# A change to a kernel

A Trainium2 kernel in raw Bass. Each change is traced through the code before it is run; then its result is given, and at the end why.

## The inputs

From the reference program:

~~~python
D_MODEL = 1024
BATCH = 1
SEQ = 256
DEPTH = 2
CHUNK = 64
EPS = 1e-6
POOL_WINDOWS = (2, 4, 8, 16)
POOL_GROUP = D_MODEL // 4
POOL_WIDTH = 4 * POOL_GROUP
SGU_LEN = 128
SGU_HEAD_DIM = 128
SGU_WIDTH = D_MODEL
SGU_HEADS = SGU_WIDTH // SGU_HEAD_DIM
GLA_HEADS = 4
GLA_KW = D_MODEL // 2
GLA_VW = D_MODEL
GLA_DK = GLA_KW // GLA_HEADS
GLA_DV = GLA_VW // GLA_HEADS
GLA_RANK = 16
GLA_TAU = 16.0
SB_HEAD_DIM = 128
SB_WIDTH = D_MODEL
SB_HEADS = SB_WIDTH // SB_HEAD_DIM
SB_QBLOCK = 128
EVEN_SIZES = (POOL_WIDTH, SGU_WIDTH, SGU_WIDTH, POOL_WIDTH + SGU_WIDTH)
ODD_SIZES = (GLA_KW, GLA_KW, GLA_VW, GLA_RANK, SB_WIDTH, SB_WIDTH, SB_WIDTH, GLA_VW + SB_WIDTH)
EVEN_IN = sum(EVEN_SIZES)
ODD_IN = sum(ODD_SIZES)
EVEN_MIX = POOL_WIDTH + SGU_WIDTH
ODD_MIX = GLA_VW + SB_WIDTH
N_EVEN = (DEPTH + 1) // 2
N_ODD = DEPTH // 2
DEPTH_2 = 1
MIX_WIDTH = D_MODEL
D_CONV = MIX_WIDTH // 2
D_SSM = MIX_WIDTH - D_CONV
CONV_HEAD_DIM = 64
CONV_HEADS = D_CONV // CONV_HEAD_DIM
def setup_inputs(seed=0):
    out = dict(first_inputs(seed))
    for name, value in second_inputs(seed + 1).items():
        if name != "x":
            out[name + "_2"] = value
    return out
def setup_inputs(seed=0):
    import zlib
    import numpy as np
    out = dict(_drawn_inputs(seed))
    spreads = {}
    factors = {'pool_scale': 4.191,
     'sgu_norm_g': 8.0,
     'sgu_b': 3.499,
     'gla_gate_b': 8.0,
     'gla_norm_g': 8.0,
     'ffn1_norm_2': 7.069,
     'lambda_re_2': 64.0,
     'lambda_im_2': 22.832,
     'log_dt_2': 26.8,
     'ssm_b_re_2': 32.608,
     'ssm_b_im_2': 33.008,
     'ssm_c_re_2': 34.808,
     'ssm_c_im_2': 32.248,
     'glu_b_2': 28.426,
     'out_norm_conv_2': 27.477,
     'out_norm_ssm_2': 24.925,
     'ffn2_norm_2': 8.0}
    for name, (base, spread) in spreads.items():
        noise = np.random.default_rng([zlib.crc32(name.encode()), seed]).standard_normal(out[name].shape)
        drawn = base * np.exp(spread * noise) if base else spread * noise
        out[name] = __import__('jax').numpy.asarray(drawn.astype(out[name].dtype))
    for name, factor in factors.items():
        out[name] = (out[name] * factor).astype(out[name].dtype)
    return out
~~~

## The kernel

This version passes the check below. Parts that the changes do not touch are left out, as marked.

~~~python
from contextlib import ExitStack
import numpy as np
import concourse.bass as bass
from concourse import mybir
F32 = mybir.dt.float32
F32R = mybir.dt.float32r
U32 = mybir.dt.uint32
I32 = mybir.dt.int32
ALU = mybir.AluOpType
ACT = mybir.ActivationFunctionType
MUL, ADD, SUB, MAX, MIN = ALU.mult, ALU.add, ALU.subtract, ALU.max, ALU.min
P = 128
T = 256
D = 1024
EPS = 1e-6
# ... lines 16 to 23 left out
WORDS = 20496
# ... lines 25 to 50 left out
    def wait_ge(self, sem, value):
        if value > self.seen.get(sem.name, 0):
            self.seen[sem.name] = value
            self.e.wait_ge(sem, value)
    def step(self, ins):
        ins.then_inc(self.steps, 1)
        self.n += 1
        return self.steps, self.n
# ... lines 59 to 76 left out
def unit_list(I):
# ... lines 78 to 105 left out
    at = len(units)
# ... lines 107 to 119 left out
    at = len(units)
# ... lines 121 to 124 left out
    for j in range(8):
        cols(f"og{j}", ow, 5136 + 256 * j)
# ... lines 127 to 131 left out
    for j in range(8):
        rows(f"oo{j}", I["odd_out_w"][0], 256 * j)
    weave(ada(a1, 2, 3) + ada(a2, 0, 4), at)
    units.insert(len(units) - 2, units.pop())
    at = len(units)
    ffn("f1", I["ffn1_w_gate_2"][0], I["ffn1_w_up_2"][0], I["ffn1_w_down_2"][0])
# ... lines 138 to 141 left out
    cols("glu", I["glu_w_2"][0], 0, 512, 4)
    for j in range(4):
        rows(f"wo{j}", I["w_out_2"][0], 256 * j)
    at = len(units)
    ffn("f2", I["ffn2_w_gate_2"][0], I["ffn2_w_up_2"][0], I["ffn2_w_down_2"][0])
# ... lines 147 to 149 left out
    at = {}
# ... lines 151 to 189 left out
def build(nc, I, out):
    ctx = ExitStack()
    with ctx:
        def sb(name, shape, dt=F32):
            return ctx.enter_context(nc.sbuf_tensor(name, shape, dt))
        def sem(name):
            return ctx.enter_context(nc.semaphore(name))
# ... lines 197 to 207 left out
        SQT = sb("SQT", [P, 8, T])
        RS = sb("RS", [P, 64])
# ... lines 210 to 215 left out
        AR = sb("AR", [P, WORDS])
        pacc = ctx.enter_context(nc.psum_tensor("pacc", [P, 8, T], F32))
        pw = [ctx.enter_context(nc.psum_tensor(f"pw{i}", [P, 512], F32)) for i in range(4)]
        def ar(off, n):
            return AR[:, off:off + n]
# ... lines 221 to 224 left out
        ident = cst[:, C_ID:C_ID + P]
        ones = cst[:, C_ONE:C_ONE + P]
# ... lines 227 to 232 left out
        packs = [[("c", I["c"], 8), ("cond", I["cond_2"], 8)],
                 [("norm_g", I["norm_g"], 16), ("ada_b", I["ada_b"], 48),
                  ("pool_scale", I["pool_scale"], 8), ("sgu_norm_g", I["sgu_norm_g"], 8),
                  ("final_g", I["final_g"], 8), ("gla_gate_b", I["gla_gate_b"], 4),
                  ("gla_norm_g", I["gla_norm_g"], 8)],
                 [("b_mod", I["b_mod_2"], 72), ("ffn1_norm", I["ffn1_norm_2"], 8), ("mix_norm", I["mix_norm_2"], 8),
                  ("conv_w", I["conv_w_2"], 12), ("ssm_d", I["ssm_d_2"], 4), ("glu_b", I["glu_b_2"], 4),
                  ("out_norm_conv", I["out_norm_conv_2"], 4), ("out_norm_ssm", I["out_norm_ssm_2"], 4),
                  ("ffn2_norm", I["ffn2_norm_2"], 8)],
                 [("final_norm", I["final_norm_2"], 8), ("lam_re", I["lambda_re_2"], 16),
                  ("lam_im", I["lambda_im_2"], 16)]]
        VR = v3(AR[:, 0:4 * P], 4)
        rows, pack_n = {}, []
        for pk in packs:
            r = 0
            for name, src, n in pk:
# ... lines 249 to 253 left out
        def pack_loads(dma_start, a, s):
            r = 0
            for name, src, n in packs[a]:
                flat = src
# ... lines 258 to 262 left out
        units = unit_list(I)
# ... lines 264 to 281 left out
        d_sguw, d_sgub, d_glr, d_glw = sem("d_sguw"), sem("d_sgub"), sem("d_glr"), sem("d_glw")
        d_ssm = [sem(f"d_ssm{i}") for i in range(4)]
        s_dr = sem("s_dr")
        s_hi = sem("s_hi")
        s_lo = sem("s_lo")
        s_use = sem("s_use")
        s_ada = sem("s_ada")
# ... lines 289 to 294 stand in the diff
        s_x2 = sem("s_x2")
        s_fill = sem("s_fill")
        s_bank = [sem(f"s_bank{i}") for i in range(4)]
        s_sil = sem("s_sil")
        s_lam = sem("s_lam")
        s_rr = sem("s_rr")
        s_grh, s_grl = sem("s_grh"), sem("s_grl")
        s_sq = sem("s_sq")
        s_sqr = sem("s_sqr")
        s_r = sem("s_r")
# ... lines 305 to 321 left out
        s_dab, s_dmin, s_dln, s_dla = sem("s_dab"), sem("s_dmin"), sem("s_dln"), sem("s_dla")
# ... lines 323 to 343 left out
        s_ge, s_gelu = sem("s_ge"), sem("s_gelu")
        s_nb, s_gt, s_glu, s_nrm = sem("s_nb"), sem("s_gt"), sem("s_glu"), sem("s_nrm")
        s_fx = sem("s_fx")
        s_o = sem("s_o")
        s_out = [sem(f"s_out{i}") for i in range(4)]
        def used(name, half=1):
            return s_use, 2 * index[name] + half + 1
# ... lines 351 to 357 stand in the diff
        SIL, sil_e = PC[:, 16:32], PC[:, 32:48]
        DTC, GS, EBL, HG, NGB = PC[:, 0:16], PC[:, 48:56], PC[:, 32:48], PC[:, 32:40], PC[:, 40:44]
        FG2 = RS[:, 16:32].rearrange("p (k e) -> p k e", e=2)
        fg = col("final_g", 0, 8)
        ACC2 = ar(14720, 1024)
        GT = v3(ar(0, 4096), 16)
        VV, UU = v3(ar(4096, 2048), 2), v3(ar(6144, 2048), 8)
        AP_, S1, S2 = v3(ar(8192, 2176), 8), v3(ar(10368, 2176), 8), v3(ar(12544, 2176), 8)
        YP = v3(ar(14720, 2048), 8)
        TMP = [ar(17792, 512), ar(18304, 512)]
        GV, SV_ = v3(ar(4096, 2048), 2), v3(ar(10240, 2048), 2)
# ... lines 369 to 375 stand in the diff
        ST = v3(GK, 4)
        KE, QS = (x.rearrange("p (h n) -> p h n", h=4)[:, :, 0:P] for x in (T1, T0))
        EBH = EBL.rearrange("p (h c) -> p h c", c=4)
        YC = v3(ar(16384, 2048), 8)
        SBE = [ar(18432 + 768 * i, 384) for i in range(2)]
        SBP = [ar(18432 + 768 * i + 384, 384) for i in range(2)]
        COS, SIN, MK = (v3(ar(2048 + 1024 * i, 1024), 16) for i in range(3))
# ... lines 383 to 416 left out
        L_EVEN, L_ODD, L_F1, L_MIX, L_F2 = range(5)
        LAST_H = [None, "eg3", "sk3", "f1u10", "wb1"]
        X_FIN = {L_EVEN: 0, L_ODD: 8, L_F1: 24, L_MIX: 32, L_F2: 40}
        SQ_FIN = {L_EVEN: 0, L_ODD: 16, L_F1: 24, L_MIX: 40, L_F2: 48}
        OUTS = {L_EVEN: "eo", L_ODD: "oo", L_F1: "f1d", L_MIX: "wo", L_F2: "f2d"}
        TAIL = {L_EVEN: "eo7", L_ODD: "oo7", L_F1: "f1d10", L_MIX: "wo3", L_F2: "f2d10"}
# ... lines 423 to 438 left out
        full, gone, place = {}, {"ada0": (s_mod, 1), "ada1": (s_mod, 3)}, {}
        block = ctx.enter_context(nc.Block())
        @block.tensor
        def _(eng):
# ... lines 443 to 447 left out
            def open_(name, until=None, hold=False):
                b = order.pop(0)
                if not hold:
                    order.append(b)
                for mark in bank_free[b]:
                    p.wait_ge(*mark)
                if until is None:
                    bank_n[b] += 1
                    until = (s_bank[b], bank_n[b])
                bank_free[b] = until if isinstance(until, list) else [until]
                gone[name] = bank_free[b][0]
                place[name] = b
                return pw[b]
            def back(name):
                order.append(place[name])
            def close(ins, *names):
                ins.then_inc(s_fill, 1)
                fill_n[0] += 1
                for name in names:
                    full[name] = (s_fill, fill_n[0])
            def mm(o, a, b, start=True, stop=True):
                return eng.matmul(o, a, b, start=start, stop=stop, skip_group_check=True)
            def mm3(o, a, b, start, stop):
                mm(o, a[0], b[0], start, False)
                mm(o, a[0], b[1], False, False)
                return mm(o, a[1], b[0], False, stop)
            def warm(n, name):
                pb = open_(name, (s_fill, fill_n[0] + 1))
                for _ in range(n):
                    last = mm(pb[:, 0:P], ident, ones)
                close(last, name)
            def ada(key):
                for what, c in plan.get(key, ()):
                    if what == "sum":
                        pb = open_(f"ada{c}", (s_chk, c - 1), True)
                        p.wait_ge(*ada_done(8 * c + 7))
                        for j in range(4):
                            last = mm(v3(pb[32 * j:32 * j + 32, 0:T], 8), ones[:, 0:32],
                                      v3(ACC[:, :], 8)[:, :, 32 * j:32 * j + 32])
                        close(last, f"ada{c}")
                    elif what == "add":
                        back(f"ada{c}")
# ... lines 490 to 499 left out
            def hpair(L, k, sl=slice(0, T)):
                p.wait_ge(s_hl, 8 * L + k + 1)
                return hh[:, k, sl], hl[:, k, sl]
            def cols_T(L, name, until=None):
                k, a = unit(name)
                pb = open_(name, until)
                for half in range(2):
                    H, Lo = piece(2 * k + half, a)
                    for kk in range(4):
                        for m in range(2):
                            sl = slice(m * P, m * P + P)
                            last = mm3(pb[:, m * T:m * T + T], (H[:, kk, sl], Lo[:, kk, sl]),
                                       hpair(L, 4 * half + kk), half == 0 and kk == 0 and m == 0,
                                       half == 1 and kk == 3)
                    last.then_inc(s_use, 1)
                full[name] = used(name)
            def cols_N(L, name):
                k, a = unit(name)
                pb = open_(name)
                for half in range(2):
                    H, Lo = piece(2 * k + half, a)
                    for kk in range(4):
                        for m in range(2):
                            last = mm3(pb[:, m * T:m * T + T], hpair(L, 4 * half + kk, slice(m * P, m * P + P)),
# ... lines 524 to 527 left out
            def stats(pb, w, i, at, first, stop):
                p.wait_ge(s_sq, at + 1)
                n = pb.shape[1] // 2
                for m in range(2):
                    last = mm(pb[:, n * m:n * m + n], SQT[:, i, m * P:m * P + P], w, first and m == 0, stop)
                last.then_inc(s_sqr, 1)
            def spread(name, c, z, until=None, hold=False):
                pb = open_(name, until, hold)
                p.wait_ge(s_r, z)
                for m in range(2):
                    last = mm(pb[:, m * P:m * P + P], RS[:, c + m:c + m + 1].to_broadcast([P, P]), ident)
                close(last, name)
            def out_rows(L, name, i, first, last_, tail=None, mid=None):
# ... lines 541 to 544 left out
                def product(W, h, n):
                    sl = slice(n * P, n * P + P)
# ... lines 547 to 567 left out
            def finish(L, weights=None):
                st = {}
                def sums(q):
                    for k in (2 * q, 2 * q + 1):
                        w = ones if weights is None else weights[:, k, :].unsqueeze(2).to_broadcast([P, 2, 64])
                        stats(st["pb"][:, 0:256], w, k, SQ_FIN[L] + k, k == 0, k == 7)
                def tail(q):
                    if q == 0:
                        st["pb"] = open_(f"fin{L}", None, True)
                    if q >= 2:
                        sums(q - 2)
                    if q == 3:
                        sums(2)
                        sums(3)
                        full[f"fin{L}"] = (s_sqr, SQ_FIN[L] + 8)
                return tail
            def norm_mod(L, z):
                ada("tail " + TAIL[L - 1])
                back(f"fin{L - 1}")
# ... lines 587 to 590 left out
                back(f"r{L}")
            n0, n1, n2, n3 = pack_n
            def ada_half(m):
# ... lines 594 to 596 left out
                for j in range(8):
                    last = mm(pacc[:, j, c * P:c * P + P], slot(g)[:, j * P:j * P + P],
                              SIL[:, m % 8:m % 8 + 1].to_broadcast([P, P]), m == 1 and j % 2 == 0, False)
                last.then_inc(s_adp, 1)
            def ada_sum(c, js, name):
                for j in js:
                    last = mm(pacc[:, j, c * P:c * P + P], (ACC, ACC2)[c][:, j * P:j * P + P], ones, False, True)
                close(last, name)
            p.wait_ge(d_id, 16)
            p.wait_ge(d_vec[0], n_vec[0])
            pb = open_("vc0")
            close(eng.transpose(pb[:, 0:n0], VR[0:n0, 0, :], ident[0:n0, 0:n0]), "vc0")
            ada_half(1)
            ada_half(3)
            def turn(x, name):
                for q in range(4):
                    pb = open_(f"{name}{q}")
                    for kk in range(2):
                        for m in range(2):
                            last = eng.transpose(pb[:, kk * T + m * P:kk * T + m * P + P],
                                                 x[:, m, (2 * q + kk) * P:(2 * q + kk) * P + P], ident)
                    close(last, f"{name}{q}")
            p.wait_ge(d_x, 16)
            turn(XN, "xt")
            pb = open_("vc1")
            c0 = 0
            for i, n in ((1, n1), (2, n2), (3, n3)):
                p.wait_ge(d_vec[i], n_vec[i])
                last = eng.transpose(pb[:, c0:c0 + n], VR[0:n, i, :], ident[0:n, 0:n])
                c0 += n
            close(last, "vc1")
# ... lines 628 to 633 left out
            pb = open_("dt")
            p.wait_ge(s_lam, 1)
            close(eng.transpose(pb[:, 0:16], DTR, ident[0:16, 0:16]), "dt")
# ... lines 637 to 647 left out
            for q in range(2):
                pb = open_(f"sw{q}")
                for m in range(4):
                    last = eng.transpose(pb[:, m * P:m * P + P], swR[:, 4 * q + m, :], ident)
                close(last, f"sw{q}")
            for j in range(4):
                cols_T(L_EVEN, f"a{j}")
            for j in range(4):
                cols_T(L_EVEN, f"u{j}")
            p.wait_ge(s_vh, 2)
            p.wait_ge(s_swt, 1)
            for q in range(4):
                pb = open_(f"z{q}")
                for m in range(2):
                    h = 2 * q + m
                    for n in range(2):
                        last = mm(pb[:, m * T + n * P:m * T + n * P + P], VV[:, n, h * P:h * P + P], swT[:, h, :])
                close(last, f"z{q}")
            for j in EORD:
                if j == 0:
                    k, a = unit("pool")
                    for g in range(4):
# ... lines 670 to 672 left out
                        pb = open_(f"pool{g}")
# ... lines 674 to 678 left out
                        if g % 2 == 0:
                            close(last, f"pool{g}")
# ... lines 681 to 684 left out
                cols_T(L_EVEN, f"eg{j}")
            for j in range(8):
                out_rows(L_EVEN, f"eo{j}", Y_EVEN + j, j == 0, j == 7, finish(L_EVEN) if j == 7 else None)
            norm_mod(L_ODD, 2)
            cols_T(L_ODD, "qk0")
            pb = open_("gl")
            p.wait_ge(s_grl, 1)
            for k in range(8):
                last = mm3(pb[0:16, 0:T], (GRH[:, k, :], GRL[:, k, :]), hpair(L_ODD, k), k == 0, k == 7)
# ... lines 694 to 706 stand in the diff
                cols_N(L_ODD, f"gv{j}")
            p.wait_ge(s_kqe, 3)
            for blk in range(2):
                pb = open_(f"at{blk}")
                for h in range(4):
                    t0 = h * T + blk * P
                    mm(pb[:, h * P:h * P + P], T2[:, t0:t0 + P], GQ[:, t0:t0 + P])
                    last = mm(pb[0:64, h * P + 64:h * P + P], T3[:, t0:t0 + 64], GQ[:, t0 + 64:t0 + P])
                close(last, f"at{blk}")
            gates = iter(range(8))
            cols_T(L_ODD, f"og{next(gates)}")
            p.wait_ge(s_kea, 1)
            p.wait_ge(s_ked, 1)
            pb = open_("kt")
            for h in range(4):
                last = eng.transpose(pb[:, h * P:h * P + P], KE[:, h, :], ident)
            close(last, "kt")
            cols_T(L_ODD, f"og{next(gates)}")
            p.wait_ge(*gone["kt"])
            p.wait_ge(*gone["gv3"])
            for q in range(2):
                pb = open_(f"st{q}", (s_st, 2 * q + 2))
                for m in range(2):
                    h = 2 * q + m
                    last = mm(pb[:, m * T:m * T + T], KT[:, h, :], GV[:, 0, h * T:h * T + T])
                close(last, f"st{q}")
            cols_T(L_ODD, f"og{next(gates)}")
# ... lines 734 to 737 left out
            for h in range(4):
                pb = open_(f"yc{h}")
                for v in range(2):
                    vs = slice(h * T + v * P, h * T + v * P + P)
                    for blk in range(2):
                        mm(pb[:, v * T + blk * P:v * T + blk * P + P], GV[:, blk, vs], AT[:, blk, h, :],
                           v == 0 and blk == 0, blk == 0)
                    last = mm(pb[:, v * T + P:v * T + T], ST[:, h, v * P:v * P + P], QS[:, h, :], False, True)
                close(last, f"yc{h}")
# ... lines 747 to 763 stand in the diff
            def scores(h):
                pb = open_(f"sc{h}", None, True)
                mm(pb[:, 0:256], SK_[:, h, 0:128], SQ_[:, h, :])
                close(mm(pb[:, 256:384], SK_[:, h, 128:256], SQ_[:, h, 128:256], False, True), f"sc{h}")
            def weights(h):
                pb, sp = pw[place[f"sc{h}"]], SBP[h % 2]
                p.wait_ge(s_spm, 2 * h + 2)
                mm(pb[:, 0:256], negU, sp[:, 0:256], False, False)
                mm(pb[:, 128:256], negones, sp[:, 256:384], False, False)
                close(mm(pb[:, 256:384], negU, sp[:, 256:384], False, True), f"sw_{h}")
                back(f"sc{h}")
            def outs(h, pb):
                o, w = pb[:, (h % 2) * T:(h % 2) * T + T], SBE[h % 2]
                p.wait_ge(s_wm, 2 * h + 2)
                mm(o, SV_[:, 0, h * P:h * P + P], w[:, 0:256], h % 2 == 0, False)
                mm(o[:, 128:256], SV_[:, 1, h * P:h * P + P], w[:, 256:384], False, True).then_inc(s_sbo, 1)
            cols_T(L_ODD, "sq0")
            cols_T(L_ODD, "sk0")
            p.wait_ge(*gone["sv3"])
            for q in range(4):
# ... lines 784 to 787 left out
                if q < 3:
                    cols_T(L_ODD, f"sq{q + 1}")
                else:
                    out_rows(L_ODD, "oo0", Y_ODD, True, False)
                weights(2 * q)
                weights(2 * q + 1)
                if q < 3:
                    cols_T(L_ODD, f"sk{q + 1}")
                else:
                    out_rows(L_ODD, "oo1", Y_ODD + 1, False, False)
                pb = open_(f"so{q}")
# ... lines 799 to 802 left out
            for j in range(2, 8):
                out_rows(L_ODD, f"oo{j}", Y_ODD + j, False, j == 7, finish(L_ODD, FG2) if j == 7 else None)
            def s5_weights():
                yield from idle(6)
                p.wait_ge(s_cm, 2)
                for i in range(2):
                    pb = open_(f"ct{i}")
                    for m in range(4):
                        last = eng.transpose(pb[:, m * P:m * P + P], CM[i][:, m * P:m * P + P], ident)
                    close(last, f"ct{i}")
                    yield
                yield from idle(16)
                for i in range(2):
                    p.wait_ge(s_sm, 2 * i + 2)
                    for q in range(4):
                        pb = open_(f"bt{i}{q}")
                        for m in range(4):
                            last = eng.transpose(pb[:, m * P:m * P + P], SM[i][:, 4 * q + m, :], ident)
                        close(last, f"bt{i}{q}")
# ... lines 822 to 825 left out
                pb = open_("tp", None, True)
                for q in range(4):
                    for i in range(2):
                        for m in range(4):
                            last = mm(pb[32 * m:32 * m + 32, q * P:q * P + P], BK[i][:, 4 * q + m, :],
                                      CL[i][:, 4 * q + m, 0:P], q == 0 and i == 0, i == 1)
                close(last, "tp")
                yield from idle(7)
                back("tp")
            def ffn(L, tag, y0):
                for blk in range(12):
                    if blk < 11:
                        names = [f"{tag}b{blk}{m}" for m in range(2)]
                        bks = [open_(nm, None, True) for nm in names]
                        for part in range(2):
                            k, a = unit(f"{tag}{'gu'[part]}{blk}")
                            for half in range(2):
                                H, Lo = piece(2 * k + half, a)
                                for kk in range(4):
                                    for m in range(2):
                                        sl = slice(m * P, m * P + P)
# ... lines 847 to 850 left out
                        for nm in names:
                            full[nm] = used(f"{tag}u{blk}")
                            back(nm)
# ... lines 854 to 856 left out
            def xnew_back():
                yield from idle(4)
                back("xnew")
            ada("tail oo7")
            back("fin1")
# ... lines 862 to 865 left out
            back("r2")
# ... lines 867 to 872 left out
            def s5_in(h):
                bks = [open_(f"si{h}{i}") for i in range(2)]
# ... lines 875 to 880 left out
                for i in range(2):
                    for n in range(8):
                        last = mm(bks[i][:, 64 * n:64 * n + 64], BIN[h][i][:, n, :], UR[:, 8 * h + n, :], n == 0, True)
                    close(last, f"si{h}{i}")
            def s5_out(h):
                pb = open_(f"sy{h}", [(s_ysa, h + 1), (s_ysd, h + 1)])
                p.wait_ge(s_tw, 4)
                p.wait_ge(s_tp, 15)
                for n in range(8):
                    mm(pb[:, 64 * n:64 * n + 64], TOEP[:, 8 * h + n, :], UR[:, 8 * h + n, :], n == 0, False)
                for i in range(2):
                    p.wait_ge(s_sta, 2 * h + i + 1)
                    st = v3(PS[h][i], 8)
                    for n in range(8):
                        last = mm(pb[:, 64 * n + 1:64 * n + 64], CL[i][:, 8 * h + n, 32:160], st[:, n, 0:63], False, i == 1)
                close(last, f"sy{h}")
            side.rate = 0
            for j in range(2):
                cols_T(L_MIX, f"wu{j}", [(s_ura, j + 1), (s_urd, j + 1)])
            s5_in(0)
            cols_T(L_MIX, "wc0")
            s5_in(1)
            cols_T(L_MIX, "wv0")
            s5_out(0)
            cols_T(L_MIX, "wb0")
            cols_T(L_MIX, "wc1")
            s5_out(1)
            cols_T(L_MIX, "wv1")
            cols_T(L_MIX, "wb1")
            k, a = unit("glu")
            bks = [open_(f"gu{i}") for i in range(2)]
            for half in range(2):
# ... lines 913 to 915 left out
                for n in range(4):
                    for kk in range(2):
                        sl = slice(n * P, n * P + P)
# ... lines 919 to 922 left out
                if half == 0:
                    pb = open_("cs")
                    for n in range(4):
                        stats(pb[:, 0:256], ones, n, 32 + n, n == 0, n == 3)
# ... lines 927 to 943 left out
            for m in range(2):
                for q in range(2):
                    pb = open_(f"o{m}{q}")
                    for kk in range(4):
                        k = 4 * q + kk
                        p.wait_ge(s_fx, k + 1)
                        last = eng.transpose(pb[:, kk * P:kk * P + P], FX[:, k, m * P:m * P + P], ident)
                    close(last, f"o{m}{q}")
            assert cur[0] == len(main)
        @block.scalar
        def _(eng):
# ... lines 955 to 957 left out
            def act(dst, src, func=ACT.Copy, **kw):
                return eng.activation(dst, src, func, **kw)
# ... lines 960 to 979 left out
            def evac(name, dst, **kw):
                s.wait_ge(*full[name])
                act(dst, pw[place[name]][:, :] if "src" not in kw else kw.pop("src"), **kw).then_inc(
                    s_bank[place[name]], 1)
            def yhigh(i, src, ready):
                s.wait_ge(*ready)
                s.wait_ge(*y_free(i))
                act(f2(YH[:, i % 3]), src).then_inc(s_yh, 1)
            def modulate(L, sh, ks=range(8)):
                for k in ks:
# ... lines 990 to 992 left out
                    act(hh[:, k, :], SQT[:, k, :], ACT.Identity, bias=sh[:, k:k + 1]).then_inc(s_hh, 1)
            def squares(L):
                for n in range(8):
                    s.wait_ge(s_x, X_FIN[L] + n + 1)
                    act(SQT[:, n, :], xT[:, n, :], ACT.Square).then_inc(s_sq, 1)
            pack_loads(eng.dma_start, 0, d_vec[0])
            eng.dma_start(cst[:, 0:P], I["consts"][:, 0:P]).then_inc(d_id, 16)
            eng.dma_start(XN, I["x"].rearrange("o (a p) n -> p (o a) n", p=P)).then_inc(d_x, 16)
# ... lines 1001 to 1005 left out
            eng.dma_start(cst[:, P:], I["consts"][:, P:]).then_inc(d_cst, 16)
            s.wait_ge(d_x, 16)
            for m in range(2):
                act(ar(8192 + 1024 * m, 1024), XN[:, m, :], ACT.Square, accum_out=RS[:, 6 + m:7 + m]).then_inc(s_x2, 1)
            for q in range(4):
                evac(f"xt{q}", xT[:, 2 * q:2 * q + 2, :], src=v3(pw[place[f"xt{q}"]][:, :], 2))
            s.wait_ge(s_r, 1)
            for m in range(2):
                act(XR[:, m, :], XN[:, m, :], scale=RS[:, m:m + 1]).then_inc(s_xr, 1)
            for q in range(4):
                evac(f"xr{q}", SQT[:, 2 * q:2 * q + 2, :], src=v3(pw[place[f"xr{q}"]][:, :], 2))
            evac("dt", DTC, src=pw[place["dt"]][:, 0:16], func=ACT.Exp)
            s.wait_ge(s_gs, 1)
            for k in range(8):
                s.wait_ge(*gone[f"xr{k // 2}"])
                act(SQT[:, k, :], SQT[:, k, :], scale=GS[:, k:k + 1]).then_inc(s_u, 1)
            s.wait_ge(s_lam, 2)
            act(RR[:, :], RS[:, 32:48], ACT.Exp).then_inc(s_rr, 1)
# ... lines 1024 to 1037 left out
            for j in range(4):
                pieces(f"v{j}")
                evac(f"v{j}", VV[:, :, 256 * j:256 * j + 256], src=v3(pw[place[f"v{j}"]][:, :], 2))
            side.rate = 1
            side.gens.append(v_squares())
            for q in range(2):
                evac(f"sw{q}", swT[:, 4 * q:4 * q + 4, :], src=v3(pw[place[f"sw{q}"]][:, :], 4))
            for j in range(4):
                pieces(f"a{j}")
                evac(f"a{j}", AP_[:, 2 * j:2 * j + 2, 16:272], src=v3(pw[place[f"a{j}"]][:, :], 2))
            for j in range(4):
                pieces(f"u{j}")
                evac(f"u{j}", UU[:, 2 * j:2 * j + 2, :], src=v3(pw[place[f"u{j}"]][:, :], 2))
            s.wait_ge(d_glr, 16)
            act(f2(GRH[:, :, :]), f2(GRW[:, :, :])).then_inc(s_grh, 1)
            for j in EORD:
# ... lines 1054 to 1056 left out
                if j == 0:
                    k = unit("pool")
                    for g in range(4):
# ... lines 1060 to 1066 left out
                        act(YP[:, 2 * g + 1, :], pb[:, T:2 * T], scale=col("pool_scale", 2 * g + 1)).then_inc(
                            s_bank[place[f"pool{g}"]], 1)
# ... lines 1069 to 1072 left out
                evac(f"eg{j}", f2(GT[:, 2 * j:2 * j + 2, :]), func=ACT.Silu)
# ... lines 1074 to 1080 left out
            modulate(L_ODD, M1[:, 0:8])
            eng.preload_act_table_set("natural_log_exp_and_others")
            def decay():
                for q in range(2):
                    pb, e = pw[place[f"lw{q}"]], T4[:, 2 * q * T:2 * q * T + 2 * T]
                    s.wait_ge(*full[f"lw{q}"])
                    for m in range(2):
                        h = 2 * q + m
                        s.wait_ge(s_dmin, 2 * q + m)
# ... lines 1090 to 1097 left out
                act(EBL.unsqueeze(2), BC[:, :, 63:64], ACT.Exp, scale=1.0 / 16).then_inc(s_ebl, 1)
                act(T2, T1, ACT.Exp, scale=-1.0 / 16).then_inc(s_e2, 1)
                yield
                act(T0, T1, ACT.Exp, scale=1.0 / 16).then_inc(s_e1, 1)
                yield
                s.wait_ge(s_dd, 1)
                act(T3, T3, ACT.Exp, scale=1.0 / 16).then_inc(s_e3, 1)
# ... lines 1105 to 1111 stand in the diff
                evac(f"qk{j}", (GQ if j < 2 else GK)[:, (j % 2) * 512:(j % 2) * 512 + 512],
                     scale=float(P) ** -0.5 if j < 2 else 1.0)
            for j in range(4):
                pieces(f"gv{j}")
                evac(f"gv{j}", GV[:, :, 256 * j:256 * j + 256], src=v3(pw[place[f"gv{j}"]][:, :], 2))
            side.flush()
            eng.preload_act_table_set("silu_and_others")
# ... lines 1119 to 1122 left out
            for blk in range(2):
                evac(f"at{blk}", AT[:, blk], src=v3(pw[place[f"at{blk}"]][:, :], 4))
            def gate(j):
                pieces(f"og{j}")
                evac(f"og{j}", f2(GT[:, 2 * j:2 * j + 2, :]), func=ACT.Silu)
            gate(0)
            evac("kt", KT, src=v3(pw[place["kt"]][:, :], 4))
            gate(1)
            gate(2)
            for h in range(4):
                evac(f"yc{h}", YC[:, 2 * h:2 * h + 2, :], src=v3(pw[place[f"yc{h}"]][:, :], 2))
            s.wait_ge(s_hl, 8 * L_ODD + 8)
            for n in range(8):
                s.wait_ge(*gone[f"yc{n // 2}"])
                act(SQT[:, n, :], YC[:, n, :], ACT.Square).then_inc(s_sq, 1)
# ... lines 1138 to 1140 left out
            for j in range(4):
                pieces(f"sv{j}")
                evac(f"sv{j}", SV_[:, :, 256 * j:256 * j + 256], src=v3(pw[place[f"sv{j}"]][:, :], 2))
            def sq(q):
                pieces(f"sq{q}")
                evac(f"sq{q}", SQ_[:, 2 * q:2 * q + 2, :], src=v3(pw[place[f"sq{q}"]][:, :], 2),
                     scale=float(P) ** -0.5)
            def sk(q):
                pieces(f"sk{q}")
                evac(f"sk{q}", SK_[:, 2 * q:2 * q + 2, :], src=v3(pw[place[f"sk{q}"]][:, :], 2))
# ... lines 1151 to 1157 left out
            def weights(h):
                s.wait_ge(*full[f"sw_{h}"])
                act(SBE[h % 2], pw[place[f"sc{h}"]][:, 0:384], ACT.Exp).then_inc(s_bank[place[f"sc{h}"]], 1)
# ... lines 1161 to 1184 left out
            squares(L_ODD)
            cut_on(L_ODD)
            eng.preload_act_table_set("silu_and_others")
            def zeros(off, n):
                act(ar(off, n), one_c.to_broadcast([P, n]), scale=0.0).then_inc(s_tz, 1)
            def s5_prep():
# ... lines 1191 to 1197 left out
                for i in range(2):
                    s.wait_ge(d_ssm[2 + i], 16)
                    act(CM[i].rearrange("p (m e n) -> p m e n", m=4, e=2),
                        CR[i].unsqueeze(2).to_broadcast([P, 4, 2, 64])).then_inc(s_cm, 1)
                yield from idle(5)
                for i in range(2):
                    s.wait_ge(*full[f"ct{i}"])
                    pb = pw[place[f"ct{i}"]][:, :].rearrange("p (a e n) -> p a e n", a=16, e=2)
                    for e in range(2):
                        r = slice(64 * e, 64 * e + 64)
# ... lines 1208 to 1210 left out
                        else:
                            last.then_inc(s_bank[place[f"ct{i}"]], 1)
# ... lines 1213 to 1220 left out
                for i in range(2):
                    for q in range(4):
                        evac(f"bt{i}{q}", f2(BIN[q // 2][i][:, 4 * (q % 2):4 * (q % 2) + 4, :]))
# ... lines 1224 to 1234 left out
                act(MK, RS[:, 32:48].unsqueeze(2).to_broadcast([P, 16, 64]), ACT.Exp, scale=4.0).then_inc(s_mk, 1)
# ... lines 1236 to 1244 left out
                for m in range(4):
                    for blk in range(4):
# ... lines 1247 to 1250 left out
                        else:
                            last.then_inc(s_bank[b], 1)
# ... lines 1253 to 1317 left out
            for n in range(4):
                s.wait_ge(s_cv, 1 + n // 2)
                act(SQT[:, n, :], YCV[:, n, :], ACT.Square).then_inc(s_sq, 1)
# ... lines 1321 to 1323 left out
            for n in range(4):
# ... lines 1325 to 1328 left out
                else:
                    last.then_inc(s_bank[place[f"gu{n // 2}"]], 1)
            yhigh(Y_C0, f2(YCV[:, 0:2, :]), (s_nrm, 1))
            yhigh(Y_C1, f2(YCV[:, 2:4, :]), gone["cr"])
            for n in range(4):
                s.wait_ge(s_glu, n + 1)
                act(SQT[:, 4 + n, :], YS[:, n, :], ACT.Square).then_inc(s_sq, 1)
# ... lines 1336 to 1345 left out
            s.wait_ge(s_r, 9)
            for m in range(2):
                for q in range(2):
                    b = place[f"o{m}{q}"]
                    if q == 0:
                        s.wait_ge(*full[f"o{m}{q}"])
                        act(OUT[:, m, 0:512], pw[b][:, :], scale=RS[:, m:m + 1]).then_inc(s_bank[b], 1)
# ... lines 1353 to 1358 left out
        def _(eng):
# ... lines 1360 to 1406 left out
            def ylow(i, src):
                v.wait_ge(s_yh, i + 1)
                tt(f2(YL[:, i % 3]), src, f2(YH[:, i % 3]).bitcast(F32), SUB).then_inc(s_yl, 1)
            def rsqrt(dst, src, scale, w, t, bank=None, signal=True, eps=EPS):
                a = ts(t, src, scale, eps, MUL, ADD)
                if bank is None:
                    v.wait_ge(*v.step(a))
                else:
                    a.then_inc(s_bank[place[bank]], 1)
                    v.wait_ge(*gone[bank])
                return newton(dst, w, t, signal)
            def newton(dst, w, t, signal=True):
# ... lines 1419 to 1427 left out
                if signal:
                    last.then_inc(s_r, 1)
# ... lines 1430 to 1475 left out
            eng.tensor_copy(VC[:, 0:n0], pw[place["vc0"]][:, 0:n0]).then_inc(s_bank[place["vc0"]], 1)
# ... lines 1477 to 1490 left out
            eng.tensor_copy(DTR.rearrange("p (e n) -> p e n", e=2),
                            AR[0:16, 2688:2690].unsqueeze(2).to_broadcast([16, 2, 64])).then_inc(s_lam, 1)
# ... lines 1493 to 1500 left out
            tt(RS[:, 32:48], col("lam_re", 0, 16), DTC, MUL).then_inc(s_lam, 1)
# ... lines 1502 to 1511 left out
            def v_norm():
                yield from idle(2)
                v.wait_ge(s_vsq, 2)
                r = rsqrt(PC[:, 58:60], PC[:, 56:58], 1.0 / D, PC[:, 60:62], PC[:, 62:64], signal=False)
# ... lines 1516 to 1520 left out
            def windows():
                src = AP_
# ... lines 1523 to 1525 left out
                for g, w in enumerate((2, 4, 8, 16)):
                    dst = (S1, S2)[g % 2]
                    half = w // 2
                    for c in range(2 * g, 8, 2):
                        r = slice(c, c + 2)
                        a = v.step(tt(dst[:, r, 16:272], src[:, r, 16:272], src[:, r, 16 - half:272 - half], ADD))
# ... lines 1532 to 1540 left out
                    src = dst
# ... lines 1542 to 1555 left out
            for q in range(4):
                pb = pw[place[f"z{q}"]]
                v.wait_ge(*full[f"z{q}"])
                for m in range(2):
                    h = 2 * q + m
                    a = stt(out=v3(TMP[m][:, 0:T], 2), in0=v3(pb[:, m * T:m * T + T], 2), scalar=col("sgu_norm_g", h),
                            in1=bB[:, h * P:h * P + P].unsqueeze(1).to_broadcast([P, 2, P]), op0=MUL, op1=ADD)
                    if m == 0:
                        v.wait_ge(*v.step(a))
                    else:
                        a.then_inc(s_bank[place[f"z{q}"]], 1)
# ... lines 1567 to 1603 left out
            modulate(L_ODD, M1[:, 0:8])
            def decay():
                for q in range(2):
                    pb = pw[place[f"lw{q}"]]
                    for m in range(2):
                        h = 2 * q + m
                        v.wait_ge(s_dab, h + 1)
                        ts(T0[:, h * T:h * T + T], pb[:, m * T:m * T + T], col("gla_gate_b", h), 0.0,
                           ADD, MIN).then_inc(s_dmin, 1)
                    v.wait_ge(s_dmin, 2 * q + 2)
# ... lines 1614 to 1622 left out
                tt(T3.rearrange("p (c n) -> p c n", n=64), BC[:, :, 63:64].to_broadcast([P, 16, 64]), BC,
# ... lines 1624 to 1645 left out
            gates = iter(range(8))
            v.wait_ge(s_kqe, 3)
            v.wait_ge(s_ebl, 1)
            tt(KE[:, :, 0:64], T3.rearrange("p (h n) -> p h n", h=4)[:, :, 0:64],
               EBH[:, :, 1:2].to_broadcast([P, 4, 64]), MUL).then_inc(s_ked, 1)
            tt(QS[:, :, 64:P], GQ.rearrange("p (h n) -> p h n", h=4)[:, :, P + 64:T],
               EBH[:, :, 2:3].to_broadcast([P, 4, 64]), MUL).then_inc(s_ked, 1)
            pieces(f"og{next(gates)}")
            pieces(f"og{next(gates)}")
            for q in range(2):
                pb = pw[place[f"st{q}"]]
                v.wait_ge(*full[f"st{q}"])
                for m in range(2):
                    eng.tensor_copy(ST[:, 2 * q + m, :], pb[:, m * T:m * T + T]).then_inc(s_st, 1)
            pieces(f"og{next(gates)}")
# ... lines 1661 to 1667 stand in the diff
                v.wait_ge(*full[f"gr{q}"])
                for m in range(2):
                    for n in (4 * q + 2 * m, 4 * q + 2 * m + 1):
                        a = stt(out=YC[:, n, :], in0=YC[:, n, :], scalar=col("gla_norm_g", n),
                                in1=pb[:, m * T:m * T + T], op0=MUL, op1=MUL)
                        if n % 4 < 3:
                            v.wait_ge(*v.step(a))
                        else:
                            a.then_inc(s_bank[place[f"gr{q}"]], 1)
                            v.wait_ge(*gone[f"gr{q}"])
                        v.wait_ge(*gone[f"og{n // 2}"])
                        b = tt(GT[:, n, :], GT[:, n, :], YC[:, n, :], MUL)
                    b.then_inc(s_yf, 1)
                pieces(f"og{next(gates)}")
# ... lines 1682 to 1690 left out
            for q in range(4):
# ... lines 1692 to 1701 left out
                v.wait_ge(*gone[f"og{j}"])
                tt(g2, g2, pw[place[f"so{q}"]][:, :], MUL).then_inc(s_bank[place[f"so{q}"]], 1)
# ... lines 1704 to 1710 left out
            update(L_ODD, M1[:, 16:24])
# ... lines 1712 to 1715 left out
            t4, d4, w4 = RS[:, 0:4], RS[:, 8:12], RS[:, 4:8]
# ... lines 1717 to 1719 left out
            a.then_inc(s_bank[place["fin1"]], 1)
# ... lines 1721 to 1772 left out
            def products(out_, a, pa, b, pb, op, t, done):
# ... lines 1774 to 1776 left out
                v.step(tt(x, a.unsqueeze(1).to_broadcast(shape), pa.unsqueeze(3).to_broadcast(shape), MUL))
                yield from idle(2)
                m = v.step(tt(y, b.unsqueeze(1).to_broadcast(shape), pb.unsqueeze(3).to_broadcast(shape), MUL))
                yield from idle(2)
                v.wait_ge(*m)
                for e in range(2):
                    r = slice(64 * e, 64 * e + 64)
                    tt(out_[r, :, :, 16 * e:16 * e + 16], x[r], y[r], op).then_inc(done, 1)
                    yield from idle(2)
                v.wait_ge(done, v_done[done.name] + 2)
                v_done[done.name] += 2
            v_done = {s_sm.name: 0, s_cl.name: 0}
            def s5_weights():
                R, Q = PW
                bd = lambda x: x.unsqueeze(2).to_broadcast([P, 16, 16])
# ... lines 1792 to 1813 left out
            def s5_tables():
                v.wait_ge(*v.step(tt(TX, tvec.rearrange("p (c s) -> p s c", s=4)[:, 0:1, :].to_broadcast([P, 16, 64]),
                                     TH.unsqueeze(2).to_broadcast([P, 16, 64]), MUL)))
# ... lines 1817 to 1826 left out
            def s5_skip():
                x = v3(XP[0][:, 0:512], 16)
                v.wait_ge(s_dr, 1)
                v.wait_ge(*v.step(tt(x, cst[:, C_I32:C_I32 + 32].unsqueeze(1).to_broadcast([P, 16, 32]),
# ... lines 1831 to 1839 left out
            def ffn(tag, y0, n0):
                for blk in range(12):
                    if blk < 11:
                        pieces(f"{tag}g{blk}")
                        pieces(f"{tag}u{blk}")
                        for m in range(2):
                            b = place[f"{tag}b{blk}{m}"]
                            v.wait_ge(s_sl, n0 + 2 * blk + m + 1)
                            tt(fbuf(blk, m), fbuf(blk, m), pw[b][:, T:2 * T], MUL).then_inc(s_bank[b], 1)
# ... lines 1849 to 1878 left out
            def scale_half(tiles, name, gname):
                rb = pw[place[name]][:, 0:T]
                v.wait_ge(*full[name])
                for n in range(4):
# ... lines 1883 to 1885 left out
                    elif n == 3:
                        a.then_inc(s_bank[place[name]], 1)
            def s5_states(h):
# ... lines 1889 to 1897 left out
                tt(p4, re[:, :], S_, MUL).then_inc(s_bank[place[f"si{h}0"]], 1)
# ... lines 1899 to 1902 left out
                tt(p3, im[:, :], C_, MUL).then_inc(s_bank[place[f"si{h}1"]], 1)
# ... lines 1904 to 1932 left out
            def copy(dst, src):
                return eng.tensor_copy(dst, src)
# ... lines 1935 to 1937 left out
            def gelu(h):
                y, e = f2(YS[:, 2 * h:2 * h + 2, :]), f2(SQT[:, 4 + 2 * h:6 + 2 * h, :])
# ... lines 1940 to 1947 left out
            def win(nm, mid=None):
# ... lines 1949 to 1952 left out
                if nm[1] == "v":
# ... lines 1954 to 1956 left out
                    tt(zp, zp, v3(pw[b][:, :], 2), MUL).then_inc(s_bank[b], 1)
# ... lines 1958 to 1983 left out
            rsqrt(RS[:, 0:2], pw[place["cs"]][:, 0:256:128], 1.0 / 512, RS[:, 2:4], RS[:, 4:6], "cs")
# ... lines 1985 to 1998 left out
            rsqrt(RS[:, 0:2], pw[place["ss"]][:, 0:256:128], 1.0 / 512, RS[:, 2:4], RS[:, 4:6], "ss", eps=16 * EPS)
# ... lines 2000 to 2016 left out
            for m in range(2):
# ... lines 2018 to 2020 left out
                ts(OUT[:, m, 512:1024], pw[b][:, :], RS[:, m:m + 1], None, MUL).then_inc(s_bank[b], 1)
        @block.gpsimd
        def _(eng):
# ... lines 2024 to 2026 left out
                                         pattern=([[0, heads]] if heads else []) + [[1, P]], channel_multiplier=-1)
            pack_loads(eng.dma_start, 2, d_vec[2])
            pack_loads(eng.dma_start, 3, d_vec[3])
            eng.dma_start(AR[0:16, 2688:2690], I["log_dt_2"].rearrange("o (j e) -> (o j) e", e=2)).then_inc(d_vec[3], 16)
            g.wait_ge(*landed(19))
            eng.dma_start(swR, I["sgu_w"].rearrange("o h t s -> t (o h) s")).then_inc(d_sguw, 16)
# ... lines 2033 to 2039 stand in the diff
            for buf in (AP_, S1, S2):
                eng.memset(buf[:, :, 0:16], 0.0).then_inc(s_pad, 1)
            g.wait_ge(*full["lw1"])
            g.wait_ge(*g.step(eng.memset(T5, 1.0)))
            eng.memset(T5.rearrange("p (c n) -> p c n", n=64)[:, :, 0:1], 0.0).then_inc(s_msk, 1)
            for blk in range(2):
# ... lines 2046 to 2057 left out
            for i, nm in enumerate(("ssm_b_re_2", "ssm_b_im_2")):
                eng.dma_start(BR[i], I[nm][0].rearrange("(j e) p c -> (e p) j c", e=2)).then_inc(d_ssm[i], 16)
            for i, nm in enumerate(("ssm_c_re_2", "ssm_c_im_2")):
                eng.dma_start(CR[i], I[nm][0].rearrange("(m g) c p -> (g c) m p", g=8)).then_inc(d_ssm[2 + i], 16)
# ... lines 2062 to 2066 left out
        def _(eng):
# ... lines 2068 to 2070 left out
            for i, (nm, src, k, n) in enumerate(units):
                for h in range(2):
# ... lines 2073 to 2078 left out
                    eng.dma_start(v3(slot(g), k // 2), src[:, h * k // 2:(h + 1) * k // 2, :]).then_inc(
                        s_ring[g % RING], 16)
_INS = ["x", "c", "ada_w", "ada_b", "norm_g", "even_in_w", "pool_w", "pool_scale", "sgu_norm_g", "sgu_w", "sgu_b",
        "even_out_w", "odd_in_w", "gla_gate_w", "gla_gate_b", "gla_norm_g", "odd_out_w", "final_g", "cond_2",
# ... lines 2083 to 2100 left out
~~~

## The check

Each version is built for the chip and then run in the instruction-level simulator with its race detector on. The run must end, and the outputs must be finite and agree with the reference within bounds. A version can fail by a data race, a semaphore race, a deadlock, NaN or inf, wrong values, a read of memory that it has not written, or a refusal by the build. The simulator fills memory that was never written with NaN and refuses most reads of bytes that still belong to an earlier tile. The race detector takes semaphore waits and drains, with what follows from them, as order. Queue order serves between TensorE's matmuls and transposes, except in the row-tile case below; on another engine it does not order a compute instruction's write after an earlier compute instruction's read, whatever the distance. It also counts as data races, when nothing orders them, two engines on one PSUM bank and 32-partition quadrant, reads included; two matmuls from different row tiles of one tiling mode into one bank and quadrant; and two Pool instructions in which different Q7 cores both read or both write the same 16 partitions, the cores being counted from each operand's start partition. A wait on an engine's compute instruction covers its earlier compute instructions. Most reads of SBUF or PSUM bytes last written under another tensor's name are refused, padding included.

## Change 1, to the kernel above

~~~diff
--- before.py
+++ after.py
@@ -289,6 +289,7 @@
         s_adp = sem("s_adp")
         s_mod = sem("s_mod")
         s_chk = sem("s_chk")
+        s_glt = sem("s_glt")
         s_silu = sem("s_silu")
         s_xr = sem("s_xr")
         s_gs = sem("s_gs")
@@ -351,7 +352,7 @@
         XN = AR[:, 512:512 + 2048].rearrange("p (a n) -> p a n", a=2)
         XR = AR[:, 8192:8192 + 2048].rearrange("p (a n) -> p a n", a=2)
         E_SWR, E_SWT, E_BB = 17792, 16768, 18816
-        GLW = AR[0:16, 19840:20352]
+        GLW = [AR[32 * h:32 * h + 16, 19840:19968] for h in range(4)]
         swT, swR, bB = v3(ar(E_SWT, 1024), 8), v3(ar(E_SWR, 1024), 8), ar(E_BB, 1024)
         DTR = AR[0:16, 2560:2688]
         M0, M1, M2 = MOD[:, 0:24], MOD[:, 24:48], MOD[:, 48:120]
@@ -369,7 +370,7 @@
         SQ_, SK_ = v3(ar(6144, 2048), 8), v3(ar(8192, 2048), 8)
         GQ, GK = ar(12288, 1024), ar(13312, 1024)
         T0, T1, T2, T3, T4, T5 = (ar(14336 + 1024 * i, 1024) for i in range(6))
-        GLT = AR[0:16, 4096:4352]
+        GLT = [AR[32 * h:32 * h + 16, 4096:4352] for h in range(4)]
         BC = T1.rearrange("p (c n) -> p c n", n=64)
         AT = T5.rearrange("p (b h t) -> p b h t", b=2, h=4)
         KT = v3(T4[:, 0:512], 4)
@@ -694,13 +695,13 @@
             close(last, "gl")
             cols_T(L_ODD, "qk1")
             p.wait_ge(*gone["gl"])
-            p.wait_ge(d_glw, 16)
-            for q in range(2):
-                pb = open_(f"lw{q}", (s_dmin, 2 * q + 2))
-                for m in range(2):
-                    h = 2 * q + m
-                    last = mm(pb[:, m * T:m * T + T], GLW[:, h * P:h * P + P], GLT)
-                close(last, f"lw{q}")
+            p.wait_ge(s_glt, 3)
+            p.wait_ge(d_glw, 64)
+            lws = [open_(f"lw{q}", (s_dmin, 2 * q + 2)) for q in range(2)]
+            for h in range(4):
+                last = mm(lws[h // 2][:, (h % 2) * T:(h % 2) * T + T], GLW[h], GLT[h])
+                if h % 2 == 1:
+                    close(last, f"lw{h // 2}")
             for j in range(2, 4):
                 cols_T(L_ODD, f"qk{j}")
             for j in range(4):
@@ -747,17 +748,20 @@
             cols_T(L_ODD, f"og{next(gates)}")
             cols_T(L_ODD, f"og{next(gates)}")
             pb = open_("gs")
-            for n in range(8):
-                c = 2 * (n // 2)
-                stats(pb[:, 64 * c:64 * c + 128], ones[:, 0:64], n, 8 + n, n == 0, n % 2 == 1)
+            p.wait_ge(s_sq, 16)
+            for e in range(2):
+                for j in range(4):
+                    mm(pb[32 * j:32 * j + 32, 0:T], ones[:, 0:32], SQT[:, 2 * j + e, :], e == 0, e == 1).then_inc(s_sqr, 1)
             full["gs"] = (s_sqr, 16)
             cols_T(L_ODD, f"og{next(gates)}")
+            grs = [open_(f"gr{q}") for q in range(2)]
+            p.wait_ge(s_r, 3)
+            for h in range(4):
+                r = slice(32 * h, 32 * h + 1)
+                last = mm(grs[h // 2][:, (h % 2) * T:(h % 2) * T + T], ones[r, :], SQT[r, 0, :])
+                if h % 2 == 1:
+                    close(last, f"gr{h // 2}")
             for q in range(2):
-                pb = open_(f"gr{q}")
-                p.wait_ge(s_r, 3)
-                for c in range(4):
-                    last = mm(pb[:, c * P:c * P + P], RS[:, 4 * q + c:4 * q + c + 1].to_broadcast([P, P]), ident)
-                close(last, f"gr{q}")
                 cols_T(L_ODD, f"og{next(gates)}")
             for j in range(4):
                 cols_N(L_ODD, f"sv{j}")
@@ -1105,7 +1109,13 @@
                 yield
             for j in range(4):
                 if j == 1:
-                    evac("gl", GLT, src=pw[place["gl"]][0:16, 0:T])
+                    s.wait_ge(*full["gl"])
+                    for h in range(4):
+                        last = act(GLT[h], pw[place["gl"]][0:16, 0:T])
+                        if h < 3:
+                            last.then_inc(s_glt, 1)
+                        else:
+                            last.then_inc(s_bank[place["gl"]], 1)
                 if j == 2:
                     side.gens.append(decay())
                 pieces(f"qk{j}")
@@ -1661,7 +1671,7 @@
             pieces(f"og{next(gates)}")
             pieces(f"og{next(gates)}")
             v.wait_ge(*full["gs"])
-            rsqrt(RS[:, 0:8], pw[place["gs"]][:, 0:512:64], 1.0 / 256, RS[:, 8:16], RS[:, 16:24], "gs")
+            rsqrt(SQT[:, 0, :], pw[place["gs"]][:, 0:T], 1.0 / 256, SQT[:, 1, :], SQT[:, 2, :], "gs")
             pieces(f"og{next(gates)}")
             for q in range(2):
                 pb = pw[place[f"gr{q}"]]
@@ -2033,7 +2043,8 @@
             eng.dma_start(bB, I["sgu_b"].rearrange("o h t -> o (h t)").to_broadcast([P, 1024])).then_inc(d_sgub, 16)
             eng.dma_start(GRW[:, :, :], I["odd_in_w"][0, :, 2048:2064].rearrange("(k p) n -> p k n", p=P)).then_inc(
                 d_glr, 16)
-            eng.dma_start(GLW, I["gla_gate_w"][0]).then_inc(d_glw, 16)
+            for h in range(4):
+                eng.dma_start(GLW[h], I["gla_gate_w"][0, :, h * P:h * P + P]).then_inc(d_glw, 16)
             g.wait_ge(*gone["sw0"])
             g.wait_ge(*gone["sw1"])
             mask(swT, 8, ALU.is_ge).then_inc(s_swt, 1)
~~~

### Trace

1. Hunks in order.
- A new semaphore `s_glt`.
- `GLW` becomes four [16,128] views at partitions 32h, words 19840:19968.
- `GLT` becomes four [16,256] views at partitions 32h, words 4096:4352.
- PE lw block: waits `s_glt` 3 and `d_glw` 64, opens lw0 and lw1, then runs four matmuls with K=16, one per head.
- PE gs block: eight matmuls with M=32 into quadrants 32j of one bank, and `s_sqr` +8. The gr block then opens gr0 and gr1 together and runs four K=1 matmuls with operands at partition 32h.
- ScalarE: four copies of the gl bank into `GLT[h]`. The first three increment `s_glt`, the last the bank semaphore.
- VectorE: `rsqrt` now works on `SQT[:, 0..2, :]`.
- Pool: four DMAs into `GLW[h]`.

2. Space and bytes. The old `GLW` ended at 20352 and the new one ends at 19968, both below `WORDS = 20496`. `E_BB` covers 18816 to 19840, so `GLW` starts just past `bB`. All 16 rows of each `GLW[h]` are written by its own DMA, and the four DMAs add 64 to `d_glw`. `p.wait_ge(d_glw, 64)` is the full count, so no partial count among the four can satisfy it. That closes the load.

3. Is `GLT` complete before PE reads it? Copies h=0,1,2 raise `s_glt` to 3, and h=3 raises the bank semaphore of gl. PE has `p.wait_ge(*gone["gl"])` and `p.wait_ge(s_glt, 3)`. All four are covered. The source `pw[...][0:16, 0:T]` holds the 16 rank rows in partitions 0 to 15, written by the gl matmul, and ScalarE waits `full["gl"]` first. Output to partitions 32h from input at 0 starts on a quadrant boundary each time.

4. `GLT` reaches partitions 32 to 111 of words 4096:4352, where `VV` lived. The last readers of `VV` are the z matmuls. They precede the gl matmuls on PE, and the copies wait for `full["gl"]`, which covers earlier PE instructions. The overwrite is ordered.

5. The lw matmuls by hand. `lws` holds two banks, call them A for lw0 and B for lw1.
- h=0: operands at partitions 0:16, output A, columns 0:256, partitions 0 to 127.
- h=1: operands at partitions 32:48, output A, columns 256:512, partitions 0 to 127.
- h=2: operands at partitions 64:80, output B, columns 0:256.
- h=3: operands at partitions 96:112, output B, columns 256:512.
A contraction of 16 rows fits a 32-row tile, and the Trainium skill's tensor engine page says the row tile follows the start partition of the SBUF operands. So h=0 is row tile 0 and h=1 is row tile 32, in the same tiling mode (32 rows by 128 columns).

6. Does anything order h=0 before h=1? Between the two `mm` calls there is no wait. The only increment is `close(last, f"lw{h // 2}")` after h=1, and PE does not wait on it there. The waits `s_glt`, `d_glw` and the bank marks all come before h=0. Queue order does not serve across row tiles of one tiling mode that write one bank and quadrant. The Trainium skill's PSUM page records that two TensorE writes from different row tiles of one tiling mode into one bank and quadrant raise the collision error, or give silently wrong sums at small widths. Bank A is hit in all four quadrants by both. The columns 0:256 and 256:512 do not separate them, since both lie in one 2 KiB bank. The same holds for h=2 and h=3 in bank B.

7. Was this present before the change? The old code used `GLW[:, h * P:h * P + P]` and `GLT`, all at partition 0, so both heads of a bank shared row tile 0 and queue order held. The new placement removes that.

8. The gs block. Each matmul has K=128, so its row tile is the whole array, and the outputs at 32j are column tiles. For j=2: e=0 reads `SQT[:, 4, :]` with start true, e=1 reads `SQT[:, 5, :]` and stops. Clearing is per bank and quadrant, so j=3's start leaves quadrant 2 alone. Each quadrant then holds the sum over tiles 2j and 2j+1, which is head j's 256 values. `p.wait_ge(s_sq, 16)` covers all eight squares, and eight increments bring `s_sqr` from 8 to 16, matching `full["gs"]`. This part is sound.

9. `rsqrt` writes `SQT[:, 0]`, `[:, 1]` and `[:, 2]`. VectorE waits `full["gs"]`, so PE has finished reading all eight tiles. The PSUM input [128,256] is wholly written because four quadrants of 32 rows are filled. The inner lines of `newton` are partly left out, and they do not decide the verdict.

10. The gr matmuls. h=0 reads `ones[0:1, :]` and `SQT[0:1, 0, :]`; h=1 reads row 32; h=2 row 64; h=3 row 96. Each row holds its own head's result, so the values are right: K=1 broadcasts it over 128 partitions. Yet h=0 and h=1 both write `grs[0]`, and h=2 and h=3 both write `grs[1]`, again from distinct 32-row tiles with no wait between. This is the same fault, a second time.

11. Could opening gr0 and gr1 together deadlock? With four banks, gs, og, gr0 and gr1 take one each, the next og needs the bank gs frees in `rsqrt`, and `rsqrt` waits only for gs. No cycle appears.

12. Could the build refuse first? The starts 0, 32, 64 and 96 are legal tile positions, each operand pair shares its start, and outputs are fp32 within one bank. Nothing printed points to a refusal.

13. Weighing: the row-tile conflict in the lw pair is certain on every schedule, because no wait stands between the two matmuls, and it comes before the gr pair. Values, semaphores and space otherwise hold. The expected first failure is a data race on the lw0 bank.

Verdict before the run: it fails with a data race (chance of passing: 5 in 100).

### Result

The version failed with a data race.

~~~text
PsumBankConflict: PSUM bank conflict (core 0): PE WRITE(pw3) and the earlier PE WRITE(pw3) both use PSUM bank 7, partitions 0-31, and nothing orders them: the earlier instruction is PE instruction #1680 and engine PE is only synchronized with PE instructions through #1631. PSUM collision: two Tensor Engine matmuls from different row tiles (stationary operands at SBUF partitions 0 and 32, tiling mode 32x128) write the same PSUM bank quadrant (partitions 0-127 and 0-127) without ordering. The PE array runs different row tiles of one tiling mode concurrently; on trn2 this is NRT error 1004 (PSUM_COLLISION) at 4 or more fp32 columns per matmul and silently wrong sums at 1-2 columns.
Prior Instruction I-1908 :  PE Matmult wait:S[s_bank2]>=11 out=[dt.float32@pw3_set:[[512, 128], [1, 256]]] in=[dt.float32@AR_set+4096:[[20496, 16], [1, 256]], dt.float32@AR_set+19840:[[20496, 16], [1, 128]]] start_tensor_calc=True stop_tensor_calc=True tile_size=(32, 128) tile_position=(0, 0) 
Current Instruction I-1909 :  PE Matmult out=[dt.float32@pw3_set+256:[[512, 128], [1, 256]]] in=[dt.float32@AR_set+659968:[[20496, 16], [1, 256]], dt.float32@AR_set+675712:[[20496, 16], [1, 128]]] start_tensor_calc=True stop_tensor_calc=True tile_size=(32, 128) tile_position=(32, 0)  update:S[s_fill]++1
~~~

## Trying a fix

Steps 5, 6 and 10 found this. The message's #1680 (I-1908) is h=0 at tile position (0, 0), and I-1909 is h=1 at (32, 0), both writing pw3, bank 7. The h=2/h=3 pair and both gr pairs repeat the slip and need the same wait inside each bank.

~~~diff
--- before.py
+++ after.py
@@ -699,8 +699,11 @@
             p.wait_ge(d_glw, 64)
             lws = [open_(f"lw{q}", (s_dmin, 2 * q + 2)) for q in range(2)]
-            for h in range(4):
+            for h in (0, 2, 1, 3):
                 last = mm(lws[h // 2][:, (h % 2) * T:(h % 2) * T + T], GLW[h], GLT[h])
                 if h % 2 == 1:
                     close(last, f"lw{h // 2}")
+                elif h == 2:
+                    close(last)
+                    p.wait_ge(s_fill, fill_n[0])
             for j in range(2, 4):
                 cols_T(L_ODD, f"qk{j}")
@@ -757,9 +760,12 @@
             grs = [open_(f"gr{q}") for q in range(2)]
             p.wait_ge(s_r, 3)
-            for h in range(4):
+            for h in (0, 2, 1, 3):
                 r = slice(32 * h, 32 * h + 1)
                 last = mm(grs[h // 2][:, (h % 2) * T:(h % 2) * T + T], ones[r, :], SQT[r, 0, :])
                 if h % 2 == 1:
                     close(last, f"gr{h // 2}")
+                elif h == 2:
+                    close(last)
+                    p.wait_ge(s_fill, fill_n[0])
             for q in range(2):
                 cols_T(L_ODD, f"og{next(gates)}")
~~~

Heads 0 and 2 go to different banks. The wait on head 2's increment also covers head 0, so heads 1 and 3 follow both. `close(last)` without names raises `s_fill` and `fill_n` together, so later marks shift consistently, and PE waits only for its own earlier instruction. The first fault could still hide one behind it: the left-out body of `newton` on 256 columns, or a left-out user of `SQT`. Neither looks likely. Chance of passing: 82 in 100.

The patched version passed the check.

The run confirms the orders in lw and gr together; no run tested either alone, and the patched version was not run on a chip. The patch cures the fault: heads 0 and 2, in separate banks, may still overlap, as may heads 1 and 3. It gives up overlap between the two pairs, and head 1 also waits for head 2, which its bank does not need. The forecast's doubts about `newton` and other users of `SQT` rested on left-out lines; no fault showed there.

## Why change 1 failed

The deciding rule comes from the message and the Trainium skill's PSUM page: two matmuls from different row tiles of one tiling mode may not write one bank and quadrant unordered. Before the change, `GLW` and `GLT` both started at partition 0, and the gr matmuls contracted over all 128 partitions, so each bank had one row tile and queue order served.

A chip would be harmed: the skill page measured this collision as error 1004 at four or more fp32 columns, and each matmul here writes 256.

The trace in hindsight. The forecast of the trace was right. Step 6 decided it, resting on the tile positions of step 5, and the message confirms both. Step 10 named the same fault in the gr pairs, which the failing run did not reach. The patched version still writes each lw and gr bank from two row tiles, but with a completion wait between them. The build accepted the operands, which bears out step 12. Step 9 leaned partly on left-out `newton` lines, which bore no weight in the verdict.

To carry over. When a change moves small-K matmul operands to different 32-partition starts, list for each PSUM bank and quadrant the row tiles that write it; two row tiles of one tiling mode that write the same bank and quadrant need a completion wait or an explicit drain between them, even for disjoint columns; another way is to put their outputs in different banks or quadrants.
